# A change to a kernel

A Trainium2 kernel in Tile. Each change is traced through the code before it is run; then its result is given, and at the end why.

## The reference

~~~python
import math
import jax, jax.numpy as jnp
from jax import lax
import numpy as np
D_MODEL = 1024
BATCH = 1
SEQ = 1024
DEPTH = 2
CHUNK = 64
N_A_LAYERS = DEPTH // 2
N_B_LAYERS = DEPTH - N_A_LAYERS
RET_HEADS = 8
RET_QK_DIM = D_MODEL // RET_HEADS
RET_V_DIM = 2 * RET_QK_DIM
RET_QK_WIDTH = RET_HEADS * RET_QK_DIM
RET_WIDTH = RET_HEADS * RET_V_DIM
RET_IN_WIDTH = 2 * RET_QK_WIDTH + 2 * RET_WIDTH
DIFF_HEADS = 8
DIFF_HEAD_DIM = D_MODEL // (2 * DIFF_HEADS)
DIFF_V_DIM = 2 * DIFF_HEAD_DIM
DIFF_QK_WIDTH = DIFF_HEADS * 2 * DIFF_HEAD_DIM
DIFF_WIDTH = DIFF_HEADS * DIFF_V_DIM
DIFF_IN_WIDTH = DIFF_QK_WIDTH + DIFF_WIDTH
KV_WIDTH = DIFF_QK_WIDTH + DIFF_WIDTH
ROPE_THETA = 10000.0
Q_BLOCK = 128
EPS = 1e-6
kernel_name = "yoco_retention_diffattn_sandwich"
def rmsnorm(x, g):
    xf = x.astype(jnp.float32)
    y = xf * lax.rsqrt(jnp.mean(xf * xf, axis=-1, keepdims=True) + EPS)
    return (y * g.astype(jnp.float32)).astype(x.dtype)
def rope(x):
    s, dim = x.shape[1], x.shape[-1]
    half = dim // 2
    inv = ROPE_THETA ** (-jnp.arange(half, dtype=jnp.float32) / half)
    ang = jnp.arange(s, dtype=jnp.float32)[:, None] * inv[None, :]
    shape = (1, s) + (1,) * (x.ndim - 3) + (half,)
    cos = jnp.cos(ang).reshape(shape)
    sin = jnp.sin(ang).reshape(shape)
    xf = x.astype(jnp.float32)
    x1, x2 = xf[..., :half], xf[..., half:]
    return jnp.concatenate([x1 * cos - x2 * sin, x1 * sin + x2 * cos], axis=-1).astype(x.dtype)
def retention(q, k, v):
    b, s, h, dk = q.shape
    dv = v.shape[-1]
    n = s // CHUNK
    log_gamma = jnp.log1p(-jnp.exp2(-5.0 - jnp.arange(h, dtype=jnp.float32)))
    pos = jnp.arange(CHUNK, dtype=jnp.float32)
    diff = pos[:, None] - pos[None, :]
    decay_mask = jnp.where(diff[None] >= 0,
                           jnp.exp(jnp.maximum(diff, 0.0)[None] * log_gamma[:, None, None]),
                           0.0)
    q_decay = jnp.exp((pos[None, :] + 1.0) * log_gamma[:, None])[:, :, None]
    k_decay = jnp.exp((CHUNK - 1.0 - pos[None, :]) * log_gamma[:, None])[:, :, None]
    chunk_decay = jnp.exp(CHUNK * log_gamma)[None, :, None, None]
    def to_chunks(t):
        return t.astype(jnp.float32).reshape(b, n, CHUNK, h, t.shape[-1]).transpose(1, 0, 3, 2, 4)
    qc = to_chunks(q)
    kc = to_chunks(k) * (dk ** -0.5)
    vc = to_chunks(v)
    scores = jnp.einsum('nbhid,nbhjd->nbhij', qc, kc) * decay_mask[None, None]
    intra = jnp.einsum('nbhij,nbhje->nbhie', scores, vc)
    def step(state, inp):
        q_i, k_i, v_i = inp
        inter = jnp.einsum('bhcd,bhde->bhce', q_i * q_decay, state)
        state = state * chunk_decay + jnp.einsum('bhcd,bhce->bhde', k_i * k_decay, v_i)
        return state, inter
    state0 = jnp.zeros((b, h, dk, dv), jnp.float32)
    _, inter = lax.scan(step, state0, (qc, kc, vc))
    o = (intra + inter).transpose(1, 0, 3, 2, 4).reshape(b, s, h, dv)
    mu = jnp.mean(o, axis=-1, keepdims=True)
    var = jnp.mean(jnp.square(o - mu), axis=-1, keepdims=True)
    return (o - mu) * lax.rsqrt(var + EPS)
def diff_attention(q, k, v, lam):
    b, s, h, _, dh = q.shape
    dv = v.shape[-1]
    nblk = s // Q_BLOCK
    scale = dh ** -0.5
    qb = q.reshape(b, nblk, Q_BLOCK, h, 2, dh).transpose(1, 0, 2, 3, 4, 5)
    kf = k.astype(jnp.float32)
    vf = v.astype(jnp.float32)
    key_chunk = jnp.arange(s) // CHUNK
    neg = jnp.finfo(jnp.float32).min
    def block(args):
        q_i, i = args
        q_chunk = (i * Q_BLOCK + jnp.arange(Q_BLOCK)) // CHUNK
        mask = key_chunk[None, :] <= q_chunk[:, None]
        sc = jnp.einsum('bqhtd,bkhtd->bhtqk', q_i.astype(jnp.float32), kf) * scale
        p = jax.nn.softmax(jnp.where(mask, sc, neg), axis=-1)
        w = p[:, :, 0] - lam * p[:, :, 1]
        return jnp.einsum('bhqk,bkhe->bqhe', w, vf)
    out = lax.map(block, (qb, jnp.arange(nblk)))
    return out.transpose(1, 0, 2, 3, 4).reshape(b, s, h, dv)
def setup_inputs(seed: int = 0) -> dict:
    key = jax.random.key(seed)
    ks = jax.random.split(key, 16)
    f32 = jnp.float32
    def nrm(k, shape, scale):
        return jax.random.normal(k, shape, f32) * scale
    return {
        "x": nrm(ks[0], (BATCH, SEQ, D_MODEL), 1.0),
        "pre_norm": 1.0 + nrm(ks[1], (DEPTH, D_MODEL), 0.02),
        "post_norm": 1.0 + nrm(ks[2], (DEPTH, D_MODEL), 0.02),
        "w_in_a": nrm(ks[3], (N_A_LAYERS, D_MODEL, RET_IN_WIDTH), D_MODEL ** -0.5),
        "w_out_a": nrm(ks[4], (N_A_LAYERS, RET_WIDTH, D_MODEL), RET_WIDTH ** -0.5),
        "kv_norm": 1.0 + nrm(ks[5], (D_MODEL,), 0.02),
        "w_kv": nrm(ks[6], (D_MODEL, KV_WIDTH), D_MODEL ** -0.5),
        "w_in_b": nrm(ks[7], (N_B_LAYERS, D_MODEL, DIFF_IN_WIDTH), D_MODEL ** -0.5),
        "lam_q1": nrm(ks[8], (N_B_LAYERS, DIFF_HEAD_DIM), 0.1),
        "lam_k1": nrm(ks[9], (N_B_LAYERS, DIFF_HEAD_DIM), 0.1),
        "lam_q2": nrm(ks[10], (N_B_LAYERS, DIFF_HEAD_DIM), 0.1),
        "lam_k2": nrm(ks[11], (N_B_LAYERS, DIFF_HEAD_DIM), 0.1),
        "sub_norm_b": 1.0 + nrm(ks[12], (N_B_LAYERS, DIFF_V_DIM), 0.02),
        "w_out_b": nrm(ks[13], (N_B_LAYERS, DIFF_WIDTH, D_MODEL), DIFF_WIDTH ** -0.5),
    }
def reference(x, pre_norm, post_norm, w_in_a, w_out_a, kv_norm, w_kv, w_in_b,
              lam_q1, lam_k1, lam_q2, lam_k2, sub_norm_b, w_out_b):
    b, s, _ = x.shape
    k_shared = None
    v_shared = None
    for layer in range(DEPTH):
        h = rmsnorm(x, pre_norm[layer])
        if layer < N_A_LAYERS:
            proj = h @ w_in_a[layer]
            q = proj[..., :RET_QK_WIDTH].reshape(b, s, RET_HEADS, RET_QK_DIM)
            k = proj[..., RET_QK_WIDTH:2 * RET_QK_WIDTH].reshape(b, s, RET_HEADS, RET_QK_DIM)
            v = proj[..., 2 * RET_QK_WIDTH:2 * RET_QK_WIDTH + RET_WIDTH].reshape(b, s, RET_HEADS, RET_V_DIM)
            gate = proj[..., 2 * RET_QK_WIDTH + RET_WIDTH:]
            o = retention(rope(q), rope(k), v).reshape(b, s, RET_WIDTH)
            y = (o.astype(x.dtype) * jax.nn.silu(gate)) @ w_out_a[layer]
        else:
            j = layer - N_A_LAYERS
            if k_shared is None:
                kv = rmsnorm(x, kv_norm) @ w_kv
                k_shared = rope(kv[..., :DIFF_QK_WIDTH].reshape(b, s, DIFF_HEADS, 2, DIFF_HEAD_DIM))
                v_shared = kv[..., DIFF_QK_WIDTH:].reshape(b, s, DIFF_HEADS, DIFF_V_DIM)
            lambda_init = 0.8 - 0.6 * math.exp(-0.3 * layer)
            lam = (jnp.exp(jnp.sum(lam_q1[j].astype(jnp.float32) * lam_k1[j].astype(jnp.float32)))
                   - jnp.exp(jnp.sum(lam_q2[j].astype(jnp.float32) * lam_k2[j].astype(jnp.float32)))
                   + lambda_init)
            proj = h @ w_in_b[layer - N_A_LAYERS]
            q = rope(proj[..., :DIFF_QK_WIDTH].reshape(b, s, DIFF_HEADS, 2, DIFF_HEAD_DIM))
            gate = proj[..., DIFF_QK_WIDTH:]
            o = diff_attention(q, k_shared, v_shared, lam)
            o = rmsnorm(o, sub_norm_b[j]) * (1.0 - lambda_init)
            o = o.reshape(b, s, DIFF_WIDTH).astype(x.dtype)
            y = (o * jax.nn.silu(gate)) @ w_out_b[j]
        x = x + rmsnorm(y, post_norm[layer])
    return x
_drawn_inputs = setup_inputs
def setup_inputs(seed=0):
    import zlib
    import numpy as np
    out = dict(_drawn_inputs(seed))
    spreads = {}
    factors = {'kv_norm': 3.019, 'lam_k1': 8.0, 'lam_q2': 8.0, 'sub_norm_b': 5.363}
    for name, (base, spread) in spreads.items():
        noise = np.random.default_rng([zlib.crc32(name.encode()), seed]).standard_normal(out[name].shape)
        drawn = base * np.exp(spread * noise) if base else spread * noise
        out[name] = __import__('jax').numpy.asarray(drawn.astype(out[name].dtype))
    for name, factor in factors.items():
        out[name] = (out[name] * factor).astype(out[name].dtype)
    return out
~~~

## The kernel

This version passes the check below.

~~~python
import math
from contextlib import ExitStack
import numpy as np
import concourse.bass as bass
import concourse.tile as tile
from concourse import mybir
from concourse._compat import with_exitstack
from concourse.masks import make_identity
F32 = mybir.dt.float32
F32R = mybir.dt.float32r
AF = mybir.ActivationFunctionType
ALU = mybir.AluOpType
AX = mybir.AxisListType
P = 128
D = 1024
S = 1024
NC = S // P
NS = D // P
H = 8
DV = 256
EPS = 1e-6
LAM_INIT = 0.8 - 0.6 * math.exp(-0.3 * 1)
NEG = -3.0e38
def f32(ap):
    return ap.bitcast(F32)
@with_exitstack
def yoco_kernel(ctx: ExitStack, tc: tile.TileContext, a: dict):
    nc = tc.nc
    const = ctx.enter_context(tc.tile_pool(name="const", bufs=1))
    sb = ctx.enter_context(tc.tile_pool(name="sb", bufs=1))
    dram = ctx.enter_context(tc.tile_pool(name="dram", bufs=1, space=bass.MemoryType.DRAM))
    psum = ctx.enter_context(tc.tile_pool(name="psum", bufs=1, space=bass.MemoryType.PSUM))
    ogd = dram.tile([S, 2 * D], F32, name="ogd")
    y0d = dram.tile([S, D], F32, name="y0d")
    x2d = dram.tile([S, D], F32, name="x2d")
    og2d = dram.tile([S, D], F32, name="og2d")
    qd = dram.tile([H, 4, 64, S], F32, name="qd")
    kd = dram.tile([H, 2, 2, 64, S], F32, name="kd")
    vd = dram.tile([S, D], F32, name="vd")
    gd = dram.tile([S, D], F32, name="gd")
    uid = iter(range(1 << 30))
    BUFS = {"x": 4, "w": 12, "wa": 8, "st": 5, "k": 6, "m": 48, "u": 2}
    def sbuf(tag, shape, dt, nm):
        return sb.tile(shape, dt, name=f"{nm}_{next(uid)}", tag=tag, bufs=BUFS[tag])
    def xt(shape, nm, dt=F32R):
        return sbuf("x", shape, dt, nm)
    def wt(shape, nm, dt=F32R):
        return sbuf("w", shape, dt, nm)
    def wta(shape, nm, dt=F32R):
        return sbuf("wa", shape, dt, nm)
    def st_(shape, nm):
        return sbuf("st", shape, F32, nm)
    def kt(shape, nm, dt=F32):
        return sbuf("k", shape, dt, nm)
    def sm(n):
        return sbuf("m", [P, n], F32, "m")
    PB = {"g": 2, "s2": 2, "s": 1, "po": 1}
    def ps(tag, n=512):
        return psum.tile([P, n], F32, name=f"p{tag}_{next(uid)}", tag=tag, bufs=PB[tag])
    gains = const.tile([P, 25], F32, name="gains")
    g_pre0, g_pre1, g_kv, g_sub = gains[:, 0:8], gains[:, 8:16], gains[:, 16:24], gains[:, 24:25]
    ident = const.tile([P, P], F32, name="ident")
    mhalf = const.tile([P, 4], F32, name="mhalf")
    rstd = const.tile([P, NC], F32, name="rstd")
    avec = const.tile([P, NC, H], F32, name="avec")
    svec = const.tile([P, NC, H], F32, name="svec")
    s2vec = const.tile([P, NC, H], F32, name="s2vec")
    dvs = const.tile([P, 2, H], F32, name="dvs")
    mask = const.tile([P, P], F32, name="mask")
    def split(hi, lo, src, scale=None):
        if scale is None:
            nc.scalar.activation(hi, src, AF.Copy)
            nc.vector.tensor_tensor(out=lo, in0=src, in1=f32(hi), op=ALU.subtract)
        else:
            nc.scalar.activation(hi, src, AF.Copy, scale=scale)
            nc.vector.scalar_tensor_tensor(
                out=lo, in0=src, scalar=scale, in1=f32(hi), op0=ALU.mult, op1=ALU.subtract
            )
    def mm3(out, ops, first=True, last=True):
        n = 3 * len(ops)
        i = 0
        for lh, ll, rh, rl in ops:
            for l, r in ((lh, rh), (lh, rl), (ll, rh)):
                nc.tensor.matmul(out, l, r, start=(first and i == 0), stop=(last and i == n - 1))
                i += 1
    def rsqrt(out, in_, mul, add, n=1):
        t = sm(n)
        nc.vector.tensor_scalar(out=t, in0=in_, scalar1=mul, scalar2=add, op0=ALU.mult, op1=ALU.add)
        nc.gpsimd.tensor_tensor(out=out, in0=t, in1=mhalf[:, 0:n], op=ALU.pow)
    tabA = const.tile([P, 2 * S], F32, name="tabA", tag="tab")
    cosA = tabA[:, 0 : NC * 64].rearrange("p (c d) -> p c d", c=NC)
    ssinA = tabA[:, NC * 64 : NC * 192].rearrange("p (c e d) -> p c e d", c=NC, e=2)
    xT = [[xt([P, NS, 512], f"xT{th}{hl}") for hl in range(2)] for th in range(2)]
    def load_x(c, parts=1):
        th, o = c // 4, (c % 4) * P
        n = NS // parts
        st = st_([P, NS, P], "stx")
        for i in range(parts):
            sl = slice(i * n, (i + 1) * n)
            nc.sync.dma_start(st[:, sl], a["xT"][c, :, sl])
            split(xT[th][0][:, sl, o : o + P], xT[th][1][:, sl, o : o + P], st[:, sl])
    def stats_x(c):
        xr = st_([P, D], "xr")
        nc.sync.dma_start(xr, a["x"][c * P : (c + 1) * P, :])
        junk = kt([P, D], "junk")
        ssq = sm(1)
        nc.scalar.activation(junk, xr, AF.Square, accum_out=ssq)
        r = rstd[:, c : c + 1]
        rsqrt(r, ssq, 1.0 / D, EPS)
        nc.vector.tensor_scalar(out=avec[:, c, :], in0=dvs[:, 0, :], scalar1=r, scalar2=r, op0=ALU.mult, op1=ALU.mult)
        nc.vector.tensor_scalar(out=svec[:, c, :], in0=dvs[:, 1, :], scalar1=r, scalar2=None, op0=ALU.mult)
        nc.vector.tensor_tensor(out=s2vec[:, c, :], in0=svec[:, c, :], in1=svec[:, c, :], op=ALU.mult)
    def load_qkv(h, s, tiles):
        w = wt([P, 2, 512], f"wq{h}{s}")
        tiles.append(w)
        st = st_([P, 512], "stw")
        nc.sync.dma_start(st, a["wa"][h, s, :, 0:512])
        split(w[:, 0, :], w[:, 1, :], st, g_pre0[:, s : s + 1])
    def load_gate(h, s, tiles):
        w = wta([P, 2, 2, 256], f"wg{h}{s}")
        st = st_([P, 2, 256], "stg")
        nc.sync.dma_start(st, a["wa"][h, s : s + 2, :, 512:768].rearrange("s p c -> p s c"))
        for i in range(2):
            split(w[:, i, 0], w[:, i, 1], st[:, i], g_pre0[:, s + i : s + i + 1])
            tiles.append(w[:, i])
    def load_wa(h):
        wq, wg = [], []
        for s in range(NS):
            load_qkv(h, s, wq)
            if s % 2 == 1:
                load_gate(h, s - 1, wg)
        return wq, wg
    nc.sync.dma_start(gains, a["gains"])
    load_x(0, parts=2)
    wq, wg = [], []
    load_qkv(0, 0, wq)
    load_qkv(0, 1, wq)
    load_x(1)
    for s in range(2, NS):
        load_qkv(0, s, wq)
    make_identity(nc, ident)
    nc.vector.memset(mhalf, -0.5)
    nc.sync.dma_start(dvs, a["dvs"])
    nc.sync.dma_start(cosA, a["cosA"])
    nc.sync.dma_start(ssinA, a["ssinA"])
    stats_x(0)
    for s in range(0, NS, 2):
        load_gate(0, s, wg)
    nc.sync.dma_start(mask, a["mask"])
    load_x(2)
    stats_x(1)
    w_next = (wq, wg)
    def xs(c, s):
        th, o = c // 4, (c % 4) * P
        return xT[th][0][:, s, o : o + P], xT[th][1][:, s, o : o + P]
    def gemm_qkv(pqs, wq, slabs):
        for s in slabs:
            for c, pq in pqs:
                mm3(pq, [(*xs(c, s), wq[s][:, 0, :], wq[s][:, 1, :])], s == 0, s == NS - 1)
    def rotate(u):
        c = u["c"]
        pq, pp, wg = u["pq"], u["pp"], u["wg"]
        a1 = kt([P, 1024], "a1")
        r1, r2 = kt([P, 1024], "r1", F32R), kt([P, 768], "r2", F32R)
        t1, t2, qk, og = (a1[:, i * 256 : i * 256 + 256] for i in range(4))
        u.update(qk=qk, qkT=t1, sc=t2[:, 0:P], og=og)
        u["v"] = r1[:, 0:512].rearrange("p (a d) -> p a d", a=2)
        u["us"] = r1[:, 512:1024].rearrange("p (a d) -> p a d", a=2)
        u["kk"], u["qq"], u["ss"] = (r2[:, i * 256 : i * 256 + 256].rearrange("p (a d) -> p a d", a=2) for i in range(3))
        q4 = pq[:, 0:256].rearrange("p (f e d) -> p f e d", f=2, e=2)
        o4 = lambda t: t.rearrange("p (e f d) -> p f e d", e=2, f=2)
        cb = cosA[:, c, :].unsqueeze(1).unsqueeze(1).to_broadcast([P, 2, 2, 64])
        snb = ssinA[:, c].unsqueeze(2).to_broadcast([P, 2, 2, 64])
        nc.vector.tensor_tensor(out=o4(t1), in0=q4, in1=cb, op=ALU.mult)
        nc.vector.tensor_tensor(out=o4(t2), in0=q4[:, ::-1], in1=snb, op=ALU.mult)
        nc.gpsimd.tensor_tensor(out=qk, in0=t1, in1=t2, op=ALU.add)
        split(u["v"][:, 0, :], u["v"][:, 1, :], pq[:, 256:512], avec[:, c, u["h"] : u["h"] + 1])
    def gate_and_transpose(u):
        c, qk, qkT = u["c"], u["qk"], u["qkT"]
        pgt = u["pp"][:, 0:256]
        mm3(pgt, [(*xs(c, s), u["wg"][s][:, 0, :], u["wg"][s][:, 1, :]) for s in range(NS)])
        pt = ps("s", 256)
        nc.tensor.transpose(pt[:, 0:P], qk[:, 0:P], ident)
        nc.tensor.transpose(pt[:, P:256], qk[:, P:256], ident)
        nc.scalar.activation(qkT, pt, AF.Copy)
        nc.scalar.activation(u["og"], pgt, AF.Silu, scale=rstd[:, c : c + 1])
        if c < NC - 1:
            kk = u["kk"]
            nc.scalar.activation(kk[:, 0, :], qk[:, P:256], AF.Copy)
            nc.gpsimd.tensor_tensor(out=kk[:, 1, :], in0=qk[:, P:256], in1=f32(kk[:, 0, :]), op=ALU.subtract)
        if c > 0:
            qq = u["qq"]
            nc.scalar.activation(qq[:, 0, :], qkT[:, 0:P], AF.Copy)
            nc.gpsimd.tensor_tensor(out=qq[:, 1, :], in0=qkT[:, 0:P], in1=f32(qq[:, 0, :]), op=ALU.subtract)
    def score(u):
        qkT, sc, ss = u["qkT"], u["sc"], u["ss"]
        pS = ps("po", P)
        nc.tensor.matmul(pS, qkT[:, P:256], qkT[:, 0:P], start=True, stop=True)
        nc.vector.tensor_tensor(out=sc, in0=pS, in1=mask, op=ALU.mult)
        nc.scalar.activation(ss[:, 0, :], sc, AF.Copy)
        nc.vector.tensor_tensor(out=ss[:, 1, :], in0=sc, in1=f32(ss[:, 0, :]), op=ALU.subtract)
    state = {}
    def combine(u):
        h, c = u["h"], u["c"]
        v, us, kk, qq, ss, og = (u[x] for x in ("v", "us", "kk", "qq", "ss", "og"))
        g128 = (1.0 - 2.0 ** (-5.0 - h)) ** P
        pU, pk = u["pp"][:, 512:768], u["pp"][:, 768:1024]
        U = state.get("U")
        ops = [(ss[:, 0, :], ss[:, 1, :], v[:, 0, :], v[:, 1, :])]
        if c > 0:
            nc.scalar.activation(us[:, 0, :], U, AF.Copy, scale=g128)
            nc.vector.scalar_tensor_tensor(
                out=us[:, 1, :], in0=U, scalar=g128, in1=f32(us[:, 0, :]), op0=ALU.mult, op1=ALU.subtract
            )
            ops.append((qq[:, 0, :], qq[:, 1, :], us[:, 0, :], us[:, 1, :]))
        mm3(pU, ops)
        if c < NC - 1:
            mm3(pk, [(kk[:, 0, :], kk[:, 1, :], v[:, 0, :], v[:, 1, :])])
            Un = sbuf("u", [P, 256], F32, "U")
            if c == 0:
                nc.vector.tensor_copy(Un, pk)
            else:
                nc.vector.scalar_tensor_tensor(out=Un, in0=U, scalar=g128, in1=pk, op0=ALU.mult, op1=ALU.add)
            state["U"] = Un
        st6, mv, r = sm(6), sm(2), sm(1)
        nc.vector.bn_stats(st6, pU)
        nc.vector.bn_aggr(mv, st6)
        rsqrt(r, mv[:, 1:2], s2vec[:, c, h : h + 1], EPS)
        nc.vector.scalar_tensor_tensor(out=og, in0=pU, scalar=mv[:, 0:1], in1=og, op0=ALU.subtract, op1=ALU.mult)
        nc.vector.tensor_scalar(
            out=og, in0=og, scalar1=r, scalar2=svec[:, c, h : h + 1], op0=ALU.mult, op1=ALU.mult
        )
        nc.sync.dma_start(ogd[c * P : (c + 1) * P, h * DV : (h + 1) * DV], og)
    prev = None
    early = [ps("g"), ps("g")]
    gemm_qkv(list(enumerate(early)), w_next[0], range(NS))
    for i in range(H * NC):
        h, c = divmod(i, NC)
        if c == 0:
            wq, wg = w_next
        u = {"h": h, "c": c, "wg": wg, "pp": ps("s2", 1024)}
        u["pq"] = early[i] if i < 2 else ps("g")
        if i >= 2:
            gemm_qkv([(c, u["pq"])], wq, range(0, NS // 2))
        if prev:
            score(prev)
        if i >= 2:
            gemm_qkv([(c, u["pq"])], wq, range(NS // 2, NS))
        rotate(u)
        if prev:
            combine(prev)
        gate_and_transpose(u)
        prev = u
        if h == 0 and c + 2 < NC:
            if c + 3 < NC:
                load_x(c + 3)
            stats_x(c + 2)
        if c == (1 if h else 5) and h + 1 < H:
            w_next = load_wa(h + 1)
    score(prev)
    combine(prev)
    def load_wo(src, f, gain, hi, lo):
        st = st_([P, D], "sto")
        nc.sync.dma_start(st, src[f * P : (f + 1) * P, :])
        split(hi, lo, st, gain)
        return hi, lo
    def transposed(dst_h, dst_l, src):
        for q in range(2):
            pt = ps("s2", 512)
            for j in range(4):
                f = q * 4 + j
                nc.tensor.transpose(pt[:, j * P : (j + 1) * P], src[:, f * P : (f + 1) * P], ident)
            pv = pt.rearrange("p (j q) -> p j q", j=4)
            split(dst_h[:, q * 4 : q * 4 + 4, :], dst_l[:, q * 4 : q * 4 + 4, :], pv)
    def run(steps, lags):
        for i in range(NC + max(lags)):
            for f, lag in zip(steps, lags):
                if 0 <= i - lag < NC:
                    f(i - lag)
    gp0 = const.tile([P, D], F32, name="gp0", tag="gp")
    nc.sync.dma_start(gp0, a["post"][0:1, :].to_broadcast([P, D]))
    xw = [xt([P, 4, D], f"xw{hl}") for hl in range(2)]
    wo0 = [load_wo(a["woa"], f, None, xw[0][:, f, :], xw[1][:, f, :]) for f in range(4)]
    wo0 += [load_wo(a["woa"], f, None, wta([P, D], "woh"), wta([P, D], "wol")) for f in range(4, 8)]
    wo1 = []
    x2T = []
    T = {}
    def prep(grp, t):
        og = st_([P, D], "og")
        nc.sync.dma_start(og, ogd[t * P : (t + 1) * P, grp * D : (grp + 1) * D])
        oh, ol = kt([P, NS, P], "oh", F32R), kt([P, NS, P], "ol", F32R)
        transposed(oh, ol, og)
        T[t] = [og, oh, ol]
    def gemm0(t):
        og, oh, ol = T.pop(t)
        y = kt([P, D], "y")
        for hf in range(2):
            py = ps("g")
            cs = slice(hf * 512, hf * 512 + 512)
            mm3(py, [(oh[:, f, :], ol[:, f, :], wo0[f][0][:, cs], wo0[f][1][:, cs]) for f in range(8)])
            nc.scalar.activation(y[:, cs], py, AF.Copy)
        nc.sync.dma_start(y0d[t * P : (t + 1) * P, :], y)
        f = 8 + t
        wtag = wt if t < 6 else wta
        wo1.append(load_wo(a["woa"], f, None, wtag([P, D], "woh"), wtag([P, D], "wol")))
    def gemm1(t):
        ts_ = slice(t * P, (t + 1) * P)
        og, oh, ol = T[t]
        y = kt([P, D], "y")
        nc.sync.dma_start(y, y0d[ts_, :])
        xr = st_([P, D], "xr")
        nc.sync.dma_start(xr, a["x"][ts_, :])
        for hf in range(2):
            py = ps("g")
            cs = slice(hf * 512, hf * 512 + 512)
            mm3(py, [(oh[:, f, :], ol[:, f, :], wo1[f][0][:, cs], wo1[f][1][:, cs]) for f in range(8)])
            nc.vector.tensor_tensor(out=y[:, cs], in0=py, in1=y[:, cs], op=ALU.add)
        ssq, r = sm(1), sm(1)
        nc.scalar.activation(og, y, AF.Square, accum_out=ssq)
        rsqrt(r, ssq, 1.0 / D, EPS)
        nc.vector.scalar_tensor_tensor(out=y, in0=y, scalar=r, in1=gp0, op0=ALU.mult, op1=ALU.mult)
        nc.vector.tensor_tensor(out=xr, in0=y, in1=xr, op=ALU.add)
        nc.sync.dma_start(x2d[ts_, :], xr)
        ssq2, r2 = sm(1), sm(1)
        nc.scalar.activation(og, xr, AF.Square, accum_out=ssq2)
        rsqrt(r2, ssq2, 1.0 / D, EPS)
        nc.scalar.activation(y, xr, AF.Copy, scale=r2)
        T[t] = y
    def fin1(t):
        th, o = t // 4, (t % 4) * P
        if t % 4 == 0:
            x2T.append([xt([P, NS, 512], f"x2T{th}{hl}") for hl in range(2)])
        transposed(x2T[th][0][:, :, o : o + P], x2T[th][1][:, :, o : o + P], T.pop(t))
    run([lambda t: prep(0, t), gemm0], [0, 1])
    run([lambda t: prep(1, t), gemm1, fin1], [0, 1, 2])
    tabB = const.tile([P, 2 * S], F32, name="tabB", tag="tab")
    cosB, sinB = tabB[:, 0:S], tabB[:, S:]
    nc.sync.dma_start(cosB, a["cosB"])
    nc.sync.dma_start(sinB, a["sinB"])
    gp = const.tile([P, D], F32, name="gp1", tag="gp")
    def project(th):
        tk = slice(th * 512, th * 512 + 512)
        xh, xl = x2T[th]
        for p in range(4):
            for X in range(2):
                gain = g_pre1 if X == 0 else g_kv
                wb = []
                for s in range(NS):
                    st = st_([P, 512], "stb")
                    nc.sync.dma_start(st, a["wb"][X, p, s])
                    w = wt([P, 2, 512], f"wb{X}{p}{s}")
                    split(w[:, 0, :], w[:, 1, :], st, gain[:, s : s + 1])
                    wb.append(w)
                pab = []
                for half in range(2):
                    cs = slice(half * P, half * P + P)
                    pp = ps("g")
                    mm3(pp, [(wb[s][:, 0, cs], wb[s][:, 1, cs], xh[:, s, :], xl[:, s, :]) for s in range(NS)])
                    pab.append(pp)
                    yield 5.2
                pA, pB = pab
                scale = 0.125 if X == 0 else 1.0
                ta, tb = kt([P, 2, 512], "ta"), kt([P, 2, 512], "tb")
                for dst, src, tab in ((ta[:, 0], pA, cosB), (tb[:, 0], pA, sinB), (ta[:, 1], pB, sinB), (tb[:, 1], pB, cosB)):
                    nc.vector.scalar_tensor_tensor(
                        out=dst, in0=src, scalar=scale, in1=tab[:, tk], op0=ALU.mult, op1=ALU.mult
                    )
                nc.gpsimd.tensor_tensor(out=ta[:, 0], in0=ta[:, 0], in1=ta[:, 1], op=ALU.subtract)
                nc.gpsimd.tensor_tensor(out=tb[:, 0], in0=tb[:, 0], in1=tb[:, 1], op=ALU.add)
                for half, yy in enumerate((ta[:, 0], tb[:, 0])):
                    yhl = kt([P, 2, 512], "yhl", F32R)
                    split(yhl[:, 0], yhl[:, 1], yy)
                    r0 = half * 32
                    for hl in range(2):
                        for t in range(2):
                            rows = f32(yhl)[t * 64 : t * 64 + 64, hl, :]
                            if X == 0:
                                slot = 2 * t + (hl if t == 0 else 1 - hl)
                                dst = qd[2 * p : 2 * p + 2, slot, r0 : r0 + 32, tk]
                            else:
                                dst = kd[2 * p : 2 * p + 2, hl, t, r0 : r0 + 32, tk]
                            nc.sync.dma_start(dst, rows)
                vg = kt([P, 4, 256], "vg")
                for j in range(4):
                    c = th * 4 + j
                    js = slice(j * P, j * P + P)
                    pv = ps("g", 256)
                    mm3(pv, [(xh[:, s, js], xl[:, s, js], wb[s][:, 0, 256:], wb[s][:, 1, 256:]) for s in range(NS)])
                    if X == 1:
                        nc.vector.tensor_copy(vg[:, j], pv)
                    elif th == 0:
                        nc.scalar.activation(vg[:, j], pv, AF.Silu)
                    else:
                        nc.scalar.activation(vg[:, j], pv, AF.Copy)
                    yield 2.6
                dst = (gd if X == 0 else vd)[tk, p * 256 : p * 256 + 256].rearrange("(j q) e -> q j e", j=4)
                nc.sync.dma_start(dst, vg)
    nlam = const.tile([P, 1], F32, name="nlam")
    gsub = const.tile([P, 1], F32, name="gsub")
    def lambdas():
        lam = st_([P, 256], "lam")
        nc.sync.dma_start(lam, a["lam"].to_broadcast([P, 256]))
        le = sm(2)
        lp = st_([P, 2, 64], "lp")
        lv = lam.rearrange("p (a b d) -> p a b d", a=2, b=2)
        nc.vector.tensor_tensor(out=lp, in0=lv[:, :, 0, :], in1=lv[:, :, 1, :], op=ALU.mult)
        nc.vector.tensor_reduce(out=le, in_=lp, axis=AX.X, op=ALU.add)
        nc.scalar.activation(le, le, AF.Exp)
        nc.vector.tensor_tensor(out=nlam, in0=le[:, 1:2], in1=le[:, 0:1], op=ALU.subtract)
        nc.vector.tensor_scalar(out=nlam, in0=nlam, scalar1=-LAM_INIT, scalar2=None, op0=ALU.add)
        nc.vector.tensor_scalar(out=gsub, in0=g_sub, scalar1=1.0 - LAM_INIT, scalar2=None, op0=ALU.mult)
    arena = []
    def load_head(h, th):
        tk = slice(th * 512, th * 512 + 512)
        hs = slice(h * P, h * P + P)
        nt = 512 * (th + 1)
        q = wta([P, 2, 512], "q")
        nc.sync.dma_start(f32(q), qd[h, :, :, tk].rearrange("(t s) d k -> (s d) t k", t=2))
        if th == 0:
            kh = wta([P, 2, 512], "kh")
            kht = [kh[:, 0], kh[:, 1]]
            src = kd[h, 0, :, :, 0:nt].rearrange("t d k -> d t k")
            nc.sync.dma_start(f32(kh)[0:64], src)
            nc.sync.dma_start(f32(kh)[64:128], src)
            kv = wta([P, 2, 512], "kv")
            kl, v = kv[:, 0], f32(kv)[:, 1].rearrange("p (c e) -> p c e", c=4)
        else:
            kht = [wta([P, S], "kh"), wta([P, S], "kh")]
            for t in range(2):
                nc.sync.dma_start(f32(kht[t])[0:64], kd[h, 0, t])
                nc.sync.dma_start(f32(kht[t])[64:128], kd[h, 0, t])
            kl = wta([P, S], "kl")
            v = wta([P, NC, P], "v", F32)
        nc.sync.dma_start(f32(kl), kd[h, 1, :, :, 0:nt].rearrange("t d k -> (t d) k"))
        nc.sync.dma_start(v, vd[0:nt, hs].rearrange("(c p) e -> p c e", p=P))
        g = None
        if th == 0:
            g = wta([P, 4, P], "gt", F32)
            nc.sync.dma_start(g, gd[tk, hs].rearrange("(c p) e -> p c e", p=P))
        return q, kht, kl, v, g, sm(4), sm(4)
    def scores(n, j, th, hd):
        q, kht, kl, v, g, sq, r = hd
        nk = (th * 4 + j + 1) * P
        qs = slice(j * P, (j + 1) * P)
        nm, s_, rc, cf = sm(2), sm(2), sm(2), sm(1)
        Ps = [arena[0][:, n % 2 * 2 + t] for t in range(2)]
        for t in range(2):
            sc = ps("s2", 1024)
            rows = slice(t * 64, t * 64 + 64)
            for c0 in range(0, nk, 512):
                cs = slice(c0, min(nk, c0 + 512))
                nc.tensor.matmul(sc[:, cs], q[:, t, qs], kht[t][:, cs], start=True, stop=False)
                nc.tensor.matmul(sc[:, cs], q[rows, t, qs], kl[rows, cs], start=False, stop=True)
            nc.vector.memset(sc[0:64, nk - 64 : nk], NEG)
            nc.vector.tensor_reduce(out=nm[:, t : t + 1], in_=sc[:, :nk], axis=AX.X, op=ALU.max, negate=True)
            nc.scalar.activation(Ps[t][:, :nk], sc[:, :nk], AF.Exp, bias=nm[:, t : t + 1], accum_out=s_[:, t : t + 1])
        nc.vector.reciprocal(rc, s_)
        nc.vector.tensor_scalar(out=cf, in0=s_[:, 0:1], scalar1=rc[:, 1:2], scalar2=nlam, op0=ALU.mult, op1=ALU.mult)
        w = Ps[0]
        nc.vector.scalar_tensor_tensor(
            out=w[:, :nk], in0=Ps[1][:, :nk], scalar=cf, in1=w[:, :nk], op0=ALU.mult, op1=ALU.add
        )
        return w, rc
    def values(n, h, j, th, hd, w, rc):
        q, kht, kl, v, g, sq, r = hd
        b = th * 4 + j
        wT = arena[1][:, n % 2]
        ob = arena[1][:, 2 + n // 4 % 2].rearrange("p (o j e) -> p o j e", o=2, j=4)
        for k0 in range(0, b + 1, 4):
            kn = min(4, b + 1 - k0)
            pt = ps("s")
            for i in range(kn):
                nc.tensor.transpose(pt[:, i * P : (i + 1) * P], w[:, (k0 + i) * P : (k0 + i + 1) * P], ident)
            nc.scalar.activation(wT[:, k0 * P : (k0 + kn) * P], pt[:, : kn * P], AF.Copy)
        po = ps("po", P)
        for kb in range(b + 1):
            nc.tensor.matmul(po, wT[:, kb * P : (kb + 1) * P], v[:, kb, :], start=(kb == 0), stop=(kb == b))
        o = ob[:, 0, j]
        nc.scalar.activation(o, po, AF.Copy, scale=rc[:, 0:1])
        nc.scalar.activation(ob[:, 1, j], o, AF.Square, accum_out=sq[:, j : j + 1])
        last = th == 1 and h == H - 1
        if not last and j < 3:
            return
        j0, j1 = (j, j + 1) if last else (0, 4)
        m = j1 - j0
        rsqrt(r[:, j0:j1], sq[:, j0:j1], 1.0 / P, EPS, m)
        o, w_ = ob[:, 0, j0:j1], ob[:, 1, j0:j1]
        rb = r[:, j0:j1].unsqueeze(2).to_broadcast([P, m, P])
        if th == 0:
            nc.gpsimd.tensor_tensor(out=o, in0=o, in1=g[:, j0:j1], op=ALU.mult)
        nc.gpsimd.tensor_tensor(out=w_, in0=o, in1=rb, op=ALU.mult)
        t0 = th * 512
        dst = og2d[t0 + j0 * P : t0 + j1 * P, h * P : h * P + P].rearrange("(c p) e -> p c e", p=P)
        nc.sync.dma_start(dst, w_)
    def attention(units):
        prev = None
        n = 0
        for h, th in units:
            hd = load_head(h, th)
            for j in range(4):
                w, rc = scores(n, j, th, hd)
                if prev:
                    values(*prev)
                prev = (n, h, j, th, hd, w, rc)
                n += 1
                yield 0.55 * (th * 4 + j + 1)
        values(*prev)
    wob = []
    gp1 = const.tile([P, D], F32, name="gp1", tag="gp")
    def load_wob():
        nc.sync.dma_start(gp1, a["post"][1:2, :].to_broadcast([P, D]))
        t = [xt([P, 4, D], f"wob{hl}") for hl in range(2)]
        for f in range(4):
            wob.append(load_wo(a["wob"], f, gsub, t[0][:, f, :], t[1][:, f, :]))
        for f in range(4, 8):
            wob.append(load_wo(a["wob"], f, gsub, wt([P, D], "wobh"), wt([P, D], "wobl")))
    def out_prep(t):
        ts_ = slice(t * P, (t + 1) * P)
        og = st_([P, D], "og")
        nc.sync.dma_start(og, og2d[ts_, :])
        if t >= 4:
            g = st_([P, D], "g")
            nc.sync.dma_start(g, gd[ts_, :])
            nc.scalar.activation(g, g, AF.Silu)
            nc.vector.tensor_tensor(out=og, in0=og, in1=g, op=ALU.mult)
        oh, ol = kt([P, NS, P], "oh", F32R), kt([P, NS, P], "ol", F32R)
        for q in range(2):
            pt = ps("s")
            for j in range(4):
                f = q * 4 + j
                nc.tensor.transpose(pt[:, j * P : (j + 1) * P], og[:, f * P : (f + 1) * P], ident)
            pv = pt.rearrange("p (j q) -> p j q", j=4)
            split(oh[:, q * 4 : q * 4 + 4, :], ol[:, q * 4 : q * 4 + 4, :], pv)
        T[t] = oh, ol
    def out_gemm(t):
        ts_ = slice(t * P, (t + 1) * P)
        oh, ol = T.pop(t)
        y = kt([P, D], "y")
        xr = st_([P, D], "xr")
        nc.sync.dma_start(xr, x2d[ts_, :])
        sq2, sq, r = sm(2), sm(1), sm(1)
        junk = kt([P, 512], "junk")
        for hf in range(2):
            cs = slice(hf * 512, hf * 512 + 512)
            py = ps("g")
            mm3(py, [(oh[:, f, :], ol[:, f, :], wob[f][0][:, cs], wob[f][1][:, cs]) for f in range(8)])
            nc.scalar.activation(junk, py, AF.Square, accum_out=sq2[:, hf : hf + 1])
            nc.vector.tensor_tensor(out=y[:, cs], in0=py, in1=gp1[:, cs], op=ALU.mult)
            yield 5.6
        nc.vector.tensor_tensor(out=sq, in0=sq2[:, 0:1], in1=sq2[:, 1:2], op=ALU.add)
        rsqrt(r, sq, 1.0 / D, EPS)
        for hf in range(2):
            cs = slice(hf * 512, hf * 512 + 512)
            nc.vector.scalar_tensor_tensor(out=y[:, cs], in0=y[:, cs], scalar=r, in1=xr[:, cs], op0=ALU.mult, op1=ALU.add)
            nc.sync.dma_start(a["out"][ts_, cs], y[:, cs])
    def out_proj(ts):
        ts = list(ts)
        out_prep(ts[0])
        for i, t in enumerate(ts):
            if i + 1 < len(ts):
                out_prep(ts[i + 1])
            yield from out_gemm(t)
    def weave(main, side, ratio, steps=1 << 30):
        credit = 0.0
        for c in main:
            credit += c * ratio
            while credit > 0 and steps > 0:
                v = next(side, None)
                if v is None:
                    break
                credit -= v
                steps -= 1
    for _ in project(0):
        pass
    lambdas()
    arena += [xt([P, 4, S], f"arena{i}", F32) for i in range(2)]
    att = attention([(h, 0) for h in range(H)] + [(h, 1) for h in range(H)])
    weave(project(1), att, 0.63)
    load_wob()
    outs = out_proj(range(NC))
    weave(att, outs, 0.5, 6)
    for _ in outs:
        pass
def _constants():
    f = np.float32
    tok = np.arange(S, dtype=f)
    def table(half):
        inv = np.power(f(10000.0), -np.arange(half, dtype=f) / f(half))
        ang = tok[:, None] * inv[None, :]
        return np.cos(ang), np.sin(ang)
    c, s = table(64)
    cosA = np.ascontiguousarray(c.reshape(NC, P, 64).transpose(1, 0, 2))
    s = s.reshape(NC, P, 64).transpose(1, 0, 2)
    ssinA = np.ascontiguousarray(np.stack([-s, s], axis=2))
    c, s = table(32)
    cosB = np.ascontiguousarray(np.tile(c.T, (4, 1)))
    sinB = np.ascontiguousarray(np.tile(s.T, (4, 1)))
    lg = np.log1p(-np.exp2(-5.0 - np.arange(H)))
    pos = np.arange(P)[:, None] + 1.0
    dvs = np.stack([np.exp(-pos * lg[None, :]) * P**-0.5, np.exp(pos * lg[None, :])], axis=1)
    mask = (np.arange(P)[None, :] >= np.arange(P)[:, None]).astype(f)
    return {
        "cosA": cosA.astype(f),
        "ssinA": ssinA.astype(f),
        "cosB": cosB.astype(f),
        "sinB": sinB.astype(f),
        "dvs": np.ascontiguousarray(dvs).astype(f),
        "mask": mask,
    }
def _layout(i):
    x = np.asarray(i["x"])[0]
    xT = x.reshape(NC, P, NS, P).transpose(0, 3, 2, 1)
    w = np.asarray(i["w_in_a"])[0]
    q = w[:, 0:1024].reshape(D, H, 2, 64)
    k = w[:, 1024:2048].reshape(D, H, 2, 64)
    qk = np.stack([q, k], axis=3)
    v = w[:, 2048:4096].reshape(D, H, DV)
    g = w[:, 4096:6144].reshape(D, H, DV)
    wa = np.concatenate([qk.reshape(D, H, 256), v, g], axis=2)
    wa = wa.reshape(NS, P, H, 768).transpose(2, 0, 1, 3)
    wi = np.asarray(i["w_in_b"])[0]
    wkv = np.asarray(i["w_kv"])
    def rot(m):
        m = m.reshape(D, 4, 2, 2, 2, 32)
        return m.transpose(0, 1, 4, 3, 2, 5).reshape(D, 4, 256)
    wb = np.stack([np.concatenate([rot(m[:, :1024]), m[:, 1024:].reshape(D, 4, 256)], axis=2) for m in (wi, wkv)])
    wb = wb.reshape(2, NS, P, 4, 512).transpose(0, 3, 1, 2, 4)
    pre = np.asarray(i["pre_norm"])
    cols = [pre[0].reshape(NS, P).T, pre[1].reshape(NS, P).T, np.asarray(i["kv_norm"]).reshape(NS, P).T]
    cols.append(np.asarray(i["sub_norm_b"]).reshape(P, 1))
    lam = [np.asarray(i[k]).reshape(1, 64) for k in ("lam_q1", "lam_k1", "lam_q2", "lam_k2")]
    return {
        "x": x,
        "xT": xT,
        "wa": wa,
        "woa": np.asarray(i["w_out_a"])[0],
        "wb": wb,
        "wob": np.asarray(i["w_out_b"])[0],
        "gains": np.concatenate(cols, axis=1),
        "post": np.asarray(i["post_norm"]),
        "lam": np.concatenate(lam, axis=1),
    }
def kernel(**inputs):
    import concourse.bacc as bacc
    from concourse.bass_utils import run_bass_kernel_spmd
    host = {**_layout(inputs), **_constants()}
    nc = bacc.Bacc("TRN2", target_bir_lowering=False, num_devices=1)
    arrays, aps = {}, {}
    for name, v in host.items():
        v = np.ascontiguousarray(v)
        arrays[f"in_{name}"] = v
        aps[name] = nc.dram_tensor(f"in_{name}", v.shape, mybir.dt.from_np(v.dtype), kind="ExternalInput").ap()
    aps["out"] = nc.dram_tensor("out_0", (S, D), F32, kind="ExternalOutput").ap()
    with tile.TileContext(nc) as tc:
        yoco_kernel(tc, aps)
    r = run_bass_kernel_spmd(nc, [arrays], core_ids=[0])
    return np.asarray(r.results[0]["out_0"]).reshape(1, S, D)
~~~

## The check

Each version is built for the chip and then run in the instruction-level simulator with its race detector on. The run must end, and the outputs must be finite and agree with the reference within bounds. A version can fail by a data race, a semaphore race, a deadlock, NaN or inf, wrong values, a read of memory that it has not written, or a refusal by the build. The simulator fills memory that was never written with NaN and refuses most reads of bytes that still belong to an earlier tile. Tile gives a tile its slot at its first write; tiles of one tag take their slots in the order in which the code first writes them, while other ready work may be reordered; a deadlock over slots is found when the kernel is built.

## Change 1, to the kernel above

~~~diff
--- before.py
+++ after.py
@@ -510,10 +510,12 @@
     def load_wob():
         nc.sync.dma_start(gp1, a["post"][1:2, :].to_broadcast([P, D]))
         t = [xt([P, 4, D], f"wob{hl}") for hl in range(2)]
-        for f in range(4):
-            wob.append(load_wo(a["wob"], f, gsub, t[0][:, f, :], t[1][:, f, :]))
-        for f in range(4, 8):
-            wob.append(load_wo(a["wob"], f, gsub, wt([P, D], "wobh"), wt([P, D], "wobl")))
+        for f in range(8):
+            if f < 4:
+                wob.append(load_wo(a["wob"], f, gsub, t[0][:, f, :], t[1][:, f, :]))
+            else:
+                wob.append(load_wo(a["wob"], f, gsub, wt([P, D], "wobh"), wt([P, D], "wobl")))
+            yield 1.0
     def out_prep(t):
         ts_ = slice(t * P, (t + 1) * P)
         og = st_([P, D], "og")
@@ -560,6 +562,9 @@
             if i + 1 < len(ts):
                 out_prep(ts[i + 1])
             yield from out_gemm(t)
+    def chain(*gens):
+        for g in gens:
+            yield from g
     def weave(main, side, ratio, steps=1 << 30):
         credit = 0.0
         for c in main:
@@ -575,10 +580,9 @@
     lambdas()
     arena += [xt([P, 4, S], f"arena{i}", F32) for i in range(2)]
     att = attention([(h, 0) for h in range(H)] + [(h, 1) for h in range(H)])
-    weave(project(1), att, 0.63)
-    load_wob()
+    weave(project(1), att, 0.8)
     outs = out_proj(range(NC))
-    weave(att, outs, 0.5, 6)
+    weave(att, chain(load_wob(), outs), 0.8, 8 + 6)
     for _ in outs:
         pass
 def _constants():
~~~

### Trace

1. The diff, hunk by hunk.
 - `load_wob` becomes a generator: eight `yield 1.0`, same tiles (tag "x" two tiles, tag "w" eight tiles, "st" staging, `gp1`).
 - `chain(*gens)` is new host code using `yield from`.
 - `weave(project(1), att, 0.63)` becomes ratio 0.8, so attention is issued earlier relative to the writes of `qd`, `kd`, `vd`, `gd`.
 - The plain `load_wob()` call goes. `weave(att, outs, 0.5, 6)` becomes `weave(att, chain(load_wob(), outs), 0.8, 8 + 6)`. `for _ in outs: pass` stays.

2. Slots of `load_wob`. Does the later start change what "x" gives it? Tag "x" has 4 buffers. After `xT` (4), `xw` (2) and `x2T` (4), the two `arena` tiles take the places of `x2T[0]`, and the two `wob` tiles take those of `x2T[1]`. `x2T[1]` is read only by `project(1)`, and `load_wob` still starts after that weave ends. The eight "w" tiles follow the last `wb` tiles, also finished. `gsub` is written by `lambdas()` before either weave. "st" tiles are consumed by `split` in the same `load_wo`, so no held tile blocks them. This closes.

3. New operands. The bodies of `load_wo` calls are unchanged, so each operand keeps its engine and memory. This closes.

4. The ratio. Attention units are all `(h, 0)` first, then `(h, 1)`. The cost is `0.55 * (th * 4 + j + 1)`. A th=0 head costs 0.55·(1+2+3+4) = 5.5, eight cost 44. A th=1 head costs 0.55·(5+6+7+8) = 14.3. Thus `load_head(h, 1)` is issued when total credit first exceeds 44 + 14.3h.

 `project(1)` yields, per (p, X), 2·5.2 + 4·2.6 = 20.8, so 41.6 per p and 166.4 in all. At 0.63 total credit is 104.8; head 4 is the last th=1 head loaded there, at 101.2, while p=2 ends at 124.8·0.63 = 78.6. At 0.8 the total is 133.12.

5. Does a th=1 load precede the writes it needs? Head h needs block p = h//2 for both X with th=1: `qd`, `kd` and `vd` columns.
 - h=0: starts at 44; p=0 ends at 41.6·0.8 = 33.28. Ordered.
 - h=2: starts at 72.6; p=1 ends at 66.56. Ordered.
 - h=4: starts at 101.2; p=2's last yield gives 99.84, below 101.2. The next yield (p=3, X=0, first half) gives 104.0, after the `vd` store of p=2. Ordered, by 1.36.
 - h=6: starts at 129.8; p=3's last yield gives 133.12, above 129.8. Not ordered by this count.

6. The crossing for h=6, step by step. In p=3, X=1 the yields are at 151.0 and 156.0 for the two halves if counted from 145.6: 150.8 and 156.0 exactly, then 158.6, 161.2, 163.8, 166.4 for j=0..3.
 - j=1: credit total 161.2·0.8 = 128.96. Head 5 has spent 115.5, 118.25, 121.55, 125.4; since 125.4 < 158.6·0.8 = 126.88 its j=3 has already run at the j=0 yield, spending 129.8. Credit is −0.84.
 - j=2: total 131.04, credit +1.24. `while credit > 0` calls `next(att)`, which enters `hd = load_head(6, 1)`.
 The numbers clear the threshold by 1.24, so rounding cannot alter it. The "150.8/151.0" slip above does not matter to this result.

7. What has been issued by the j=2 yield of p=3, X=1? The `qd` stores of X=0 and the `kd` stores of X=1 come before the j loop, so they precede. The `vd` store comes after it: `dst = (gd if X == 0 else vd)[tk, p * 256 : p * 256 + 256]...` and `nc.sync.dma_start(dst, vg)` follow the `for j in range(4)` loop, so they run only after the j=3 yield resumes.

 `load_head(6, 1)` issues `nc.sync.dma_start(v, vd[0:nt, hs]...)` with nt = 1024 and hs = 768:896. Rows 0:512 were stored by `project(0)`. Rows 512:1024 of columns 768:896 have no earlier writer anywhere. Could Tile's dependency tracking rescue it? It follows access order: the later store becomes a write after this read, so the read is held before the write, never behind it. The read therefore takes bytes never written, on every schedule.

8. Consequence. Those bytes are NaN fill. They become `v[:, 4:8, :]` and feed `nc.tensor.matmul(po, ..., v[:, kb, :])` for kb 4..7, so a NaN would also follow downstream. Head 7 is loaded in the second weave, after the project generator has finished its store, so only head 6 is hit.

9. The second weave. Spent cost after the first: at total 131.04 head 6 j=0 brings 132.55; at 133.12 j=1 brings 135.85. Remaining attention is 158.4 − 135.85 = 22.55, worth 18.04 credit. `load_wob` takes 8, then `outs` takes 5.6 (13.6) and 5.6 (19.2). So `chain` is suspended inside `yield from outs` when `weave` returns, 10 of its 14 steps used.

10. Does `outs` survive? `chain(...)` is a temporary held only by `weave`'s argument. When it is dropped, a suspended generator is closed, and `yield from` passes the close to `outs`. `for _ in outs: pass` then finds a finished generator. The second yield of `out_gemm(0)` stands before its `nc.sync.dma_start(a["out"][ts_, cs], y[:, cs])`, so no row of `out` would be stored at all. This is a second, independent fault: the output stays unwritten.

11. Early outputs for their own sake: `out_prep(0)` and `out_prep(1)` read `og2d` rows of th=0, whose heads all finished earlier. That closes.

12. Weighing. Two faults are certain on every schedule. The read of `vd` rows 512:1024, columns 768:896 before any write is met first in execution, in `load_head(6, 1)`. The lost `outs` shows only at the end as an unwritten `out`. The build has no slot cycle in the traced tags. The forecast is a read of never-written memory; the nearest alternative is the same bytes being reported as NaN.

Verdict before the run: it reads memory that it has not written, or goes out of bounds (chance of passing: 2 in 100).

### Result

The version produced NaN or inf.

~~~text
NonfiniteError: vd_72 has 65536 nan elements, 50%
~~~

## Trying a fix

Step 7 found it: the 65536 elements of `vd_72` are its 512 unstored rows by 128 columns, half of head 6's 1024 by 128. Attention must stop before `load_head(6, 1)` until `project(1)` ends; capping steps keeps 0.8. Step 10's closed `outs` must stay open too.

~~~diff
--- before.py
+++ after.py
@@ -581,7 +581,7 @@
     arena += [xt([P, 4, S], f"arena{i}", F32) for i in range(2)]
     att = attention([(h, 0) for h in range(H)] + [(h, 1) for h in range(H)])
-    weave(project(1), att, 0.8)
-    outs = out_proj(range(NC))
-    weave(att, chain(load_wob(), outs), 0.8, 8 + 6)
+    weave(project(1), att, 0.8, 4 * (H + H - 2))
+    outs = chain(load_wob(), out_proj(range(NC)))
+    weave(att, outs, 0.8, 8 + 6)
     for _ in outs:
         pass
~~~

The cap of 56 steps covers 32 units of th=0 and 24 of heads 0 to 5, so head 6 loads after the last `vd` store. Naming the chain keeps it open for the final loop. The second weave now has 28.6 of attention, worth 22.88 credit: eight weight steps and three output steps, touching only th=0 rows. The new interleaving might still expose a slot conflict, but `load_wob` and attention share no rotating SBUF tag, so that risk is small. Chance of passing: 92 in 100.

The patched version passed the check.

The run confirms the patch: the outputs are finite and within bounds. The patched version was not run on a chip. It cures both faults, and no run tested either mend alone. It gives up the two head 6 units of the first weave, which had no valid place there. The cap guards head 6; head 4 still rests on the ratio's margin of 1.36, so a higher ratio would need recounting.

## Why change 1 failed

The decisive rule comes from the code: `weave` alone paces `attention` against `project(1)`, and a `vd` load is only as good as the stores issued before it. At 0.63 the whole first weave earned 104.83, below head 6's 129.8. A chip would be harmed too: head 6 would use whatever DRAM held. Second rule: a generator still needed after a limited drain must stay open, so a wrapper that is suspended inside it must stay referenced too.

The trace in hindsight. The forecast was right about the cause: steps 6 and 7 decided it. The checker reports it as NaN, which step 12 named only as the nearest alternative. One number is false, in step 6: "the two halves" at "151.0"; the first is at 150.8, as the step itself then says, with no effect.

The second fault, which steps 9 and 10 decided, stands in the code, but the first result does not show its effect, because the check reported the NaN. The patched version lacks it: `outs = chain(load_wob(), out_proj(range(NC)))` keeps the chain itself alive for the final loop. No run showed that fault by itself.

To carry over. When a change alters the pacing ratio between two interleaved generators, recount at which yield each consumer's load is issued and whether the producer's store lies before or after that yield. When a generator is wrapped for a limited drain and used again later, check which object stays referenced.
